# A change to a kernel

A Trainium2 kernel in raw Bass. Each change is traced through the code before it is run; then its result is given, and at the end why.

## The inputs

From the reference program:

~~~python
D_MODEL = 1024
BATCH = 1
SEQ = 512
DEPTH = 2
N_A_LAYERS = DEPTH // 2
N_B_LAYERS = DEPTH - N_A_LAYERS
D_FF = ((8 * D_MODEL // 3 + 255) // 256) * 256
N_FFN_PER_LAYER = 2
POOL_WINDOWS = (2, 4, 8, 16)
POOL_GROUPS = len(POOL_WINDOWS)
POOL_GROUP_DIM = D_MODEL // POOL_GROUPS
ATTN_GROUPS = ((128, 1), (512, 4), (2048, 16))
N_ATTN_GROUPS = len(ATTN_GROUPS)
HEAD_DIM = 64
HEADS_PER_GROUP = D_MODEL // (2 * HEAD_DIM)
QKV_WIDTH = N_ATTN_GROUPS * HEADS_PER_GROUP * HEAD_DIM
O_WIDTH = HEADS_PER_GROUP * HEAD_DIM
ROPE_THETA = 10000.0
N_NORMS_PER_LAYER = 6
RMS_EPS = 1e-6
NEG_BIG = -1e30
CTX_LEN = 256
GRID_W = 64
N_MIXERS = 4
GROUP_W = D_MODEL // N_MIXERS
D_MIX = GROUP_W * N_MIXERS
HG_DK = 64
HG_DV = 64
HG_HEADS = GROUP_W // HG_DV
HG_CHUNK = 64
GA_HEADS = GROUP_W // HEAD_DIM
GA_KV = GA_HEADS // 2
DF_V = 64
DF_QK = DF_V // 2
DF_HEADS = GROUP_W // DF_V
WN_HEADS = GROUP_W // HEAD_DIM
WN_KV = WN_HEADS // 2
WINDOW = 128
Q_BLOCK = 128
LN_EPS = 1e-5
def setup_inputs(seed=0):
    out = dict(first_inputs(seed))
    for name, value in second_inputs(seed + 1).items():
        if name != "x":
            out[name + "_2"] = value
    return out
def setup_inputs(seed=0):
    import zlib
    import numpy as np
    out = dict(_drawn_inputs(seed))
    spreads = {}
    factors = {'ctx_2': 8.0,
     'c_ctx_2': 4.564,
     'b_ada_2': 7.286,
     'hg_lb_logits_2': 8.0,
     'hg_norm_g_2': 8.0,
     'ga_q_norm_g_2': 8.0,
     'ga_k_norm_g_2': 8.0,
     'df_lambda_2': 8.0,
     'df_subln_g_2': 8.0,
     'wn_sink_2': 8.0}
    for name, (base, spread) in spreads.items():
        noise = np.random.default_rng([zlib.crc32(name.encode()), seed]).standard_normal(out[name].shape)
        drawn = base * np.exp(spread * noise) if base else spread * noise
        out[name] = __import__('jax').numpy.asarray(drawn.astype(out[name].dtype))
    for name, factor in factors.items():
        out[name] = (out[name] * factor).astype(out[name].dtype)
    return out
~~~

## The kernel

This version passes the check below. Parts that the changes do not touch are left out, as marked.

~~~python
import math
from contextlib import ExitStack, nullcontext
import numpy as np
import concourse.bass as bass
from concourse import mybir
from concourse.alu_op_type import AluOpType as ALU
F32 = mybir.dt.float32
F32R = mybir.dt.float32r
BF16 = mybir.dt.bfloat16
I32 = mybir.dt.int32
ACT = mybir.ActivationFunctionType
AX = mybir.AxisListType
# ... lines 13 to 15 left out
SEQ, CTX = 512, 256
# ... lines 17 to 20 left out
DEPTH = 2
EPS, LN_EPS = 1e-6, 1e-5
NEG = -1e30
HEAD = 64
A_WIN = (128, 128, 128)
A_DIL = (1, 4, 16)
A_HEADS = 8
GRID_W = 64
# ... lines 29 to 37 stand in the diff
NQ = TOK // P
LQ = SEQ // P
TILE = KC * P
RAW, SPLIT = 4, 2
PIECE = 2 * P
FOUR = 4 * P
GROUPS = DEPTH * 3 * D // FOUR
ADA_STAGES = (("pool",), ("ffn", 0, 1), ("ffn", 1, 0), ("dilated",), ("ffn", 1, 1))
# ... lines 46 to 59 left out
CON_WIDTHS = {"ident": P, "blk": P, "rot32": P, "invf": 1, "cnt": 4 * PAD, "sel": 4,
# ... lines 61 to 73 left out
def constants():
# ... lines 75 to 80 left out
        first = (d // 32) % 2 == 0
# ... lines 82 to 85 left out
    c["cnt"] = np.stack([np.broadcast_to(1.0 / np.minimum(np.arange(PAD) + 1, w), (P, PAD)) for w in POOL_WINDOWS], 1).reshape(P, -1)
# ... lines 87 to 94 left out
        first = ((p // h) % 2 == 0)[:, None]
# ... lines 96 to 148 left out
        for number, part in enumerate(FF_PARTS):
# ... lines 150 to 161 left out
        for what, m in POOL_TILES:
# ... lines 163 to 167 left out
        for hp, g, what in DILATED_TILES:
# ... lines 169 to 174 left out
        for what, a in MIXER_TILES:
# ... lines 176 to 200 left out
LOADED = [n for n, ada in enumerate(IS_ADA) if not ada]
# ... lines 202 to 215 left out
    before = [n for n in range(m) if (n in AHEAD) == (m in AHEAD) and (n in AHEAD or slot_of(n) == slot_of(m))]
# ... lines 217 to 224 left out
        e, step = b + 1, None
# ... lines 226 to 274 left out
        hp, g, what = fill
# ... lines 276 to 283 left out
        for _, (hp, g, what) in ends:
# ... lines 285 to 542 left out
        for step in some:
# ... lines 544 to 591 left out
        return first not in ("products", "step") or ("finish", ("i", SCANS[w // 2 % 2])) in steps
# ... lines 593 to 626 left out
    for number in range(2):
# ... lines 628 to 640 left out
        wait = 2 if a == 3 else 0
# ... lines 642 to 703 left out
    def take(self, name, k=1):
        at = self.n.get(name, 0)
        self.n[name] = at + k
        return at
# ... lines 708 to 714 left out
def build(nc, wts, par, con, tab, masks, levels, pos, x, ctx_in, out, spill, stop=None):
    ctx = ExitStack()
    with ctx:
        def sb(name, shape, dt=F32):
            return ctx.enter_context(nc.sbuf_tensor(name, shape, dt))
        def sem(name):
            return ctx.enter_context(nc.semaphore(name))
        raw = sb("raw", [P, RAW, TILE])
        wh = sb("wh", [P, SPLIT, TILE], F32R)
        wl = sb("wl", [P, SPLIT, TILE], F32R)
        xh = sb("xh", [P, KC, TOK], F32R)
        xl = sb("xl", [P, KC, TOK], F32R)
        ah = sb("ah", [P, KC * TOK], F32R)
# ... lines 728 to 741 left out
        rs = sb("rs", [P, SEQ])[:, :]
        ps = ctx.enter_context(nc.psum_tensor("ps", [P, 8, 512], F32))
        def weights_of(w, n, k, count=1):
            if n in AHEAD:
                return (xh if w is wh else xl)[:, k:k + count, SEQ:SEQ + P]
            return w[:, slot_of(n), k * P:(k + count) * P].rearrange("p (k c) -> p k c", c=P)
        def weight(w, n, k):
            return weights_of(w, n, k).rearrange("p k c -> p (k c)") if n not in AHEAD else (xh if w is wh else xl)[:, k, SEQ:SEQ + P]
# ... lines 750 to 775 left out
        pads = tb[:, 0:3 * (PAD + SEQ)].rearrange("p (s t) -> p s t", s=3)
        qkv1 = area(0, 12 * SEQ).rearrange("p (s w t) -> p s w t", s=4, w=3)
        fv3 = area(12 * SEQ, SEQ)
        pring3 = [area((13 + i) * SEQ, SEQ) for i in range(4)]
        lexp, rs_kv = area(17 * SEQ, SEQ), area(18 * SEQ, SEQ)
        mrow = lrow[:, 0:SEQ]
        cs1 = tb[:, 0:2 * SEQ].rearrange("p (s t) -> p s t", s=2)
        t1 = tb[:, 2 * SEQ:4 * SEQ].rearrange("p (s t) -> p s t", s=2)
        gains_in, ones_ready, const_in, cond_in = sem("gains_in"), sem("ones_ready"), sem("const_in"), sem("cond_in")
# ... lines 785 to 791 stand in the diff
        sq_ready, sq_used, rstd_ready = sem("sq_ready"), sem("sq_used"), sem("rstd_ready")
        act_own, dve_own = sem("act_own"), sem("dve_own")
        h0_out = sem("h0_out")
        d2p, d2a, a2d, a2p, p2d, p2a = (sem(n) for n in (
            "vector_to_tensor", "vector_to_scalar", "scalar_to_vector", "scalar_to_tensor",
            "tensor_to_vector", "tensor_to_scalar"))
        turns_full, turns_taken, roped, v_turned = sem("turns_full"), sem("turns_taken"), sem("roped"), sem("v_turned")
        s_full, max_ready, row_ready = sem("s_full"), sem("max_ready"), sem("row_ready")
        t_full, exps_ready, v_summed = sem("t_full"), sem("exps_ready"), sem("v_summed")
        rden_ready, o_taken = sem("rden_ready"), sem("o_taken")
        stored, tables_ready = sem("stored"), sem("tables_ready")
        ada_done = sem("ada_done")
        ada_taken = sem("ada_taken")
        sums_ready = sem("sums_ready")
        dist_ready, decay_ready, ops_ready = sem("dist_ready"), sem("decay_ready"), sem("ops_ready")
        turned, roped_hi = sem("turned"), sem("roped_hi")
        near_ready, far_ready, kdt_ready = sem("near_ready"), sem("far_ready"), sem("kdt_ready")
        step_full, state_ready = sem("step_full"), sem("state_ready")
        scores_full, negm_ready, scores_done = sem("scores_full"), sem("negm_ready"), sem("scores_done")
        scores_copied, table_in = sem("scores_copied"), sem("table_in")
        parts_ready, t0_ready, sq2_ready, head_rstd = sem("parts_ready"), sem("t0_ready"), sem("sq2_ready"), sem("head_rstd")
        fv_ready, v_ready, nlv_ready, aux_full, aux_done = sem("fv_ready"), sem("v_ready"), sem("nlv_ready"), sem("aux_full"), sem("aux_done")
        gate_in, gate_ready = sem("gate_in"), sem("gate_ready")
        den_given, shrink_in, shrunk, lnd_ready = sem("den_given"), sem("shrink_in"), sem("shrunk"), sem("lnd_ready")
        lcol_ready, lt_full, lrow_ready = sem("lcol_ready"), sem("lt_full"), sem("lrow_ready")
        st_full, exp_done, v_used, o_free = sem("st_full"), sem("exp_done"), sem("v_used"), sem("o_free")
        h_stored, h_back, q_silu, g_silu = sem("h_stored"), sem("h_back"), sem("q_silu"), sem("g_silu")
        i_in, i_turned, sv_ready, rms_in, rms_done = sem("i_in"), sem("i_turned"), sem("sv_ready"), sem("rms_in"), sem("rms_done")
        so_ready, so_turned, scan_out = sem("so_ready"), sem("so_turned"), sem("scan_out")
        sp_in, sp_done, sk_done = sem("sp_in"), sem("sp_done"), sem("sk_done")
        osq_ready, orms_full, orms_ready, orms_used = sem("osq_ready"), sem("orms_full"), sem("orms_ready"), sem("orms_used")
        late_full, late_taken = sem("late_full"), sem("late_taken")
        half_full, half_taken = sem("half_full"), sem("half_taken")
        block = ctx.enter_context(nc.Block())
# ... lines 826 to 832 stand in the diff
            return SEQ if layer == DEPTH - 1 and what in "qgm" else TOK
        PHASES = [("ffn", 0, 0), ("pool",), ("ffn", 0, 1), ("ffn", 1, 0), ("dilated",), ("ffn", 1, 1)]
        for layer in range(DEPTH):
            PHASES += [("ada", layer), ("mixers", layer), ("mix", layer)]
        PHASES = PHASES[:stop]
        H_TOTAL = KC * (1 + sum(p[0] in ("ffn", "pool", "dilated", "mix") for p in PHASES))
        t0, ta, tbuf = area(0, TOK), area(TOK, SEQ), area(TOK + SEQ, SEQ)
# ... lines 840 to 867 left out
        def of_unit(v, a, u, at=None):
            at, n = u["at"] if at is None else at, lanes_of(a)
# ... lines 870 to 957 left out
        def group_bank(g0, b):
            return (4 if g0 else 0) + b
        def pool_bank(m):
            return (m + 4) % 8
        def group_blocks(g0):
            return (0, 1, 2, 3) if g0 else (2, 3, 0, 1)
# ... lines 964 to 966 left out
        def _(sp):
# ... lines 968 to 978 left out
            for dst, src in ((cn[:, :], con), (area(0, NMASK), masks), (area(NMASK, NLEV), levels)):
                sp.dma_start(dst, src).then_inc(const_in, 16)
            sp.dma_start(hc[:, :, SEQ:TOK], ctx_in).then_inc(cond_in, 16)
            freed = {False: 0, True: 0}
            def load(n, src, slot_, i, per):
                ada = IS_ADA[n - RAW]
                sp.wait_ge(ada_done if ada else lo_done, i * per[ada] + (freed[ada] + 1))
                freed[ada] += 1
                sp.dma_start(raw[:, slot_, :], src).then_inc(raw_in[slot_], 16)
# ... lines 988 to 1007 left out
        def _(pool):
            c = Tally()
            def low_parts(n):
                for k in range(0, KC, PIECE // P):
                    src = raw[:, LOADED[n] % RAW, k * P:k * P + PIECE]
                    if n in AHEAD:
                        src = src.rearrange("p (k c) -> p k c", c=P)
# ... lines 1015 to 1018 left out
                ins.then_inc(lo_done, 1)
# ... lines 1020 to 1051 left out
            def mixers(layer):
                for step, *at in mixer_steps(layer):
# ... lines 1054 to 1058 left out
                    elif step == "rope":
# ... lines 1060 to 1062 left out
                        pool.tensor_tensor(lo[:, 0:SEQ], ta, hi[:, 0:SEQ].bitcast(F32), ALU.subtract).then_inc(parts_ready, 1)
            def add_square(k):
# ... lines 1065 to 1068 left out
                pool.tensor_tensor(sq_sum, sq_sum, sq[:, k % 2, :], ALU.add).then_inc(sq_used, 1)
            used = 2
            for name, *rest in PHASES:
# ... lines 1072 to 1083 left out
                if name == "pool":
                    c.take("part ready", KC)
                    def part_low(k):
                        pool.wait_ge(part_hi, c.take("part") + 1)
                        pool.tensor_tensor(alk(k), tt[:, k % 2, :], ahk(k).bitcast(F32), ALU.subtract).then_inc(a_ready, 1)
# ... lines 1089 to 1101 left out
        def _(act):
            c = Tally()
            def own(ins):
                c.take("own")
                ins.then_inc(act_own, 1)
                act.wait_ge(act_own, c.at("own"))
# ... lines 1108 to 1113 left out
            def hi(n):
                if n < NS:
                    at = LOADED[n]
                    act.wait_ge(raw_in[at % RAW], 16 * (at // RAW + 1))
                    src = raw[:, at % RAW, :]
                    if n in AHEAD:
                        act.activation(weights_of(wh, n, 0, KC), src.rearrange("p (k c) -> p k c", c=P), ACT.Copy).then_inc(hi_done, 1)
                    else:
                        act.activation(wh[:, slot_of(n), :], src, ACT.Copy).then_inc(hi_done, 1)
            def tile():
                n = c.take("tile")
                act.wait_ge(tile_done, n + 1)
                if n - 1 in ENTRIES:
                    return n
                if n in ENTRIES:
                    act.wait_ge(tile_done, n + 2)
                    hi(n + 3)
                for later in rounded_next(n):
                    hi(later)
                return n
# ... lines 1134 to 1136 left out
            def loop_tiles(n0, blocks, after):
                for b, times, step in even_runs(n0 + 2, blocks):
                    with turns(act, times) as i:
                        for j in range(4):
                            n = n0 + 4 * b + j
                            at = LOADED[n + 2]
                            act.wait_ge(tile_done, i * 4 + (n + 1))
                            act.wait_ge(raw_in[at % RAW], i * (16 * step // RAW) + 16 * (at // RAW + 1))
                            act.activation(wh[:, slot_of(n + 2), :], raw[:, at % RAW, :], ACT.Copy).then_inc(hi_done, 1)
# ... lines 1146 to 1155 left out
            def rstd(bank, to=None):
                own(act.activation(bank, bank, ACT.Ln, bias=eps_c, scale=1.0 / D))
                act.activation(bank if to is None else to, bank, ACT.Exp, scale=-0.5).then_inc(rstd_ready, 1)
# ... lines 1159 to 1186 left out
            def ffn(layer, i):
# ... lines 1188 to 1196 left out
                for number, part in enumerate(FF_PARTS):
# ... lines 1198 to 1220 left out
                    act.wait_ge(taken, n + 5)
                    f_square(m)
                f_rstd(rs if ("ffn", layer, i) == ADA_LOOP else None)
            def pool():
                h_parts("pool")
                c.take("x", KC)
                def part_high(k):
# ... lines 1228 to 1240 stand in the diff
                    act.wait_ge(taken, n + 5)
                    f_square(m)
                f_rstd()
                act.dma_start(t1[:, 1, :].bitcast(I32), pos).then_inc(cond_in, 16)
            def dilated():
                h_parts("dilated")
                def kv_high_parts():
# ... lines 1248 to 1318 left out
            def sums(w, stage):
# ... lines 1320 to 1458 left out
        def _(pe):
# ... lines 1460 to 1479 left out
            def whole(n, out_, kn, hi, lo, low_count, last_part=None):
# ... lines 1481 to 1483 left out
                pe.wait_ge(lo_done, low_count)
# ... lines 1485 to 1490 left out
            def quarter_terms(outs, n, part, kn, hi, lo, cols):
                terms = [(wh, x_, k) for k in range(kn) for x_ in (hi, lo)] + [(wl, hi, k) for k in range(kn)]
                for at in range(part * len(terms) // 4, (part + 1) * len(terms) // 4):
                    w, x_, k = terms[at]
                    if at == 2 * kn:
                        pe.wait_ge(lo_done, n + 1)
# ... lines 1497 to 1502 left out
            def tiles_loop(n0, times, kn, hi, lo, last_part):
                with pe.Fori(0, times) as i:
                    for j in range(4):
# ... lines 1506 to 1508 left out
                        whole(n, ps[:, n % 4, 0:SEQ], kn, hi, lo, i * 4 + (n + 1), last_part if j == 0 else None).then_inc(tile_done, 1)
            def chunks(k, kn, hi, lo, last_part=None):
                tiles_loop(c.take("tile", k // 4 * 4), k // 4, kn, hi, lo, last_part)
                for j in range(k % 4):
                    n = high_tile()
                    pe.wait_ge(taken, n + 1)
                    whole(n, ps[:, n % 4, 0:SEQ], kn, hi, lo, n + 1).then_inc(tile_done, 1)
            def tile():
                n = c.take("tile")
                pe.wait_ge(lo_done, n + 1)
                return n
# ... lines 1520 to 1534 left out
            def down_and_ada(part, last_part):
                n0, g0 = c.take("tile", KC), c.take("ada group", 2)
                with pe.Fori(0, 2) as i:
                    for j in range(4):
# ... lines 1539 to 1541 left out
                        whole(n, ps[:, n % 4, 0:SEQ], part, a_hi, a_lo, i * 4 + (n + 1), last_part if j == 0 else None).then_inc(tile_done, 1)
                        pe.wait_ge(raw_in[at % RAW], i * 32 + 16 * (at // RAW + 1))
                        if j == 0:
                            pe.wait_ge(ada_taken, i + (g0 + 1))
                        ada_tile(at, j, 6)
            def ada_beside(n0, k):
                at, j = LOADED[n0 + (2 if n0 in AHEAD else 1)] + 1 + k, k % GROUP_TILES
                pe.wait_ge(raw_in[at % RAW], 16 * (at // RAW + 1))
                if j == 0:
                    if k == 0:
                        pe.wait_ge(ada_taken, c.at("ada group") + 1)
                    c.take("ada group")
                ada_tile(at, j, 6 + k // GROUP_TILES)
            def turn_ada():
# ... lines 1556 to 1558 left out
                pe.wait_ge(ada_taken, c.at("ada group") + 1)
# ... lines 1560 to 1566 left out
            a_hi = lambda k, at: ahk(k)
            a_lo = lambda k, at: alk(k)
            def norm_sum(src, start, stop):
                pe.matmul(ps[:, 4 + (c.at("norm") - 1) % 2, :], ones, src, start=start, stop=stop).then_inc(sq_used, 1)
# ... lines 1571 to 1586 left out
            def first_two_tiles(tiles, with_squares=False, lag=0):
                n0, x0, h0_ = c.take("tile", 2), c.take("x", KC), c.take("part hi", KC)
                pe.wait_ge(lo_done, n0 + 1)
                def part(j, k):
                    bb, rr = tiles[j]
                    if j == 1 and k == 0:
                        pe.wait_ge(lo_done, n0 + 2)
                    ins = mm3([ps[:, b, 0:w] for b, (_, w) in zip(bb, rr)], n0 + j, k, m_hi, m_lo, rr, k == 0, k == KC - 1)
                    if k == KC - 1:
                        ins.then_inc(tile_done, 1)
                for k in range(KC + lag):
                    if k < KC:
# ... lines 1599 to 1605 left out
                        for out_, run_ in zip(outs, rr):
                            ins = pe.matmul(out_, weight(wh, n0, k), m_lo(k, run_), start=False, stop=k == KC - 1)
                        if k == KC - 1:
                            ins.then_inc(tile_done, 1)
# ... lines 1610 to 1618 left out
            def enter(banks_):
                n0, x0, h0_ = c.take("tile", len(banks_)), c.take("x", KC), c.take("part hi", KC)
                def third(k):
                    if k == 0:
                        pe.wait_ge(lo_done, n0 + 3)
                    high_low_weights(n0 + 2, banks_[2], k)
                    return low_chunk(n0 + 2, banks_[2], k)
                pe.wait_ge(lo_done, n0 + 1)
                for k in range(ADA_FIRST):
                    ada_beside(n0, k)
                for k in range(KC):
                    pe.wait_ge(part_hi, h0_ + k + 1)
                    high_low_weights(n0, banks_[0], k)
                    if k == 0:
                        pe.wait_ge(lo_done, n0 + 2)
# ... lines 1634 to 1641 left out
                    for j in range(2):
                        ins = low_chunk(n0 + j, banks_[j], k)
                        if k == KC - 1:
                            ins.then_inc(tile_done, 1)
                sum_squares()
                if len(banks_) == 3:
                    for k in range(KC - THIRD_LAG, KC):
                        ins = third(k)
                    ins.then_inc(tile_done, 1)
            def high_low_weights(n, bank, k):
                for w, first in ((wh, k == 0), (wl, False)):
                    pe.matmul(ps[:, bank, :], weight(w, n, k), x_hi(k, 0), start=first, stop=False)
            def low_chunk(n, bank, k):
                return pe.matmul(ps[:, bank, :], weight(wh, n, k), x_lo(k, 0), start=False, stop=k == KC - 1)
# ... lines 1656 to 1664 left out
            def ffn(layer, i):
# ... lines 1666 to 1670 left out
                for number, part in enumerate(FF_PARTS):
# ... lines 1672 to 1674 left out
                    if part != FF_PARTS[-1]:
                        if has_ada_loop(number, layer, i):
                            down_and_ada(part, last_part)
                        else:
                            chunks(KC, part, a_hi, a_lo, last_part)
                for m in range(KC):
# ... lines 1681 to 1684 left out
                    whole(n, ps[:, n % 4, :], part, a_hi, a_lo, n + 1, last_part if m == 0 else None).then_inc(tile_done, 1)
# ... lines 1686 to 1688 left out
            def pool():
                settle()
                first_two_chunks()
                a0, x0 = c.take("a", KC), c.take("x", KC)
                c.take("part hi", 2 * KC)
                for what, g0 in POOL_TILES[3:]:
                    n = high_tile()
                    if what == "in":
                        pe.wait_ge(taken, n + 1)
# ... lines 1698 to 1715 stand in the diff
                    n = high_tile()
                    for number, k in enumerate(order):
                        if m == 0:
                            pe.wait_ge(x_ready, x0 + number + 1)
                        high_terms([ps[:, pool_bank(m), :]], n, k, a_hi, a_lo, [0], number == 0)
                    pe.wait_ge(lo_done, n + 1)
                    for number, k in enumerate(order):
                        ins = low_term([ps[:, pool_bank(m), :]], n, k, a_hi, [0], number == KC - 1)
                    ins.then_inc(tile_done, 1)
                f_norm()
                turn_ada()
            def dilated():
                n0 = c.at("tile")
                rows_of = [slice(HEAD * h, HEAD * (h + 1)) for h in range(2)]
                def quarter(fill, part):
# ... lines 1731 to 1744 left out
                    hi, lo = (x_hi, x_lo) if what == "q" else (a_hi, a_lo)
                    if fill == (0, 0, "k"):
                        if part == 0:
                            pe.wait_ge(lo_done, n + 1)
# ... lines 1749 to 1752 left out
                    if part == 3:
                        ins.then_inc(tile_done, 1)
# ... lines 1755 to 1760 left out
                def finish(fill):
                    hp, g, what = fill
                    bank = turns_bank()
                    pe.wait_ge(taken, n0 + DILATED_TILES.index(fill) + 5)
                    if what == "v":
                        for i in range(LQ):
                            ins = pe.transpose(ps[:, bank, i * P:(i + 1) * P], fv3[:, i * P:(i + 1) * P], ident)
                    else:
                        ins = pe.matmul(ps[:, bank, :], const("rot32"), slot(hp, g, what), start=True, stop=True)
                    ins.then_inc(turns_full, 1)
                def scores(hp, u):
# ... lines 1772 to 1776 left out
                    for i in range(4):
# ... lines 1778 to 1780 left out
                        for lane, r in enumerate(rows_of):
# ... lines 1782 to 1792 left out
                def rows(hp, g):
                    bank = turns_bank()
                    pe.wait_ge(max_ready, c.at("dilated scores"))
                    for t in range(4):
                        ins = pe.transpose(ps[:, bank, t * P:(t + 1) * P], lexp[:, t * P:(t + 1) * P], ident)
# ... lines 1798 to 1853 left out
                for m in range(0, KC, 2):
                    n, bb = pair()
                    for b, k in [(b, k) for k in range(4) for b in range(2)] if m == 0 else [(b, k) for b in range(2) for k in range(4)]:
# ... lines 1857 to 1862 left out
                        if k == 3:
                            ins.then_inc(tile_done if b else half_full, 1)
                f_norm()
            def wide(hi, lo, n_tok=TOK):
# ... lines 1867 to 1870 left out
                ins.then_inc(tile_done, 1)
# ... lines 1872 to 1933 left out
            def mixers(layer):
# ... lines 1935 to 1938 left out
                def quarter(fill, part):
                    if fill in EARLY[:2]:
                        return
                    n, cols, bank = c.at("tile"), runs(tokens(fill[0], layer)), fill_bank(fill, layer)
# ... lines 1943 to 1951 left out
                    if part == 3:
                        ins.then_inc(tile_done, 1)
# ... lines 1954 to 2057 left out
            def mix(layer):
# ... lines 2059 to 2073 left out
                for m in range(KC):
                    n, late0 = c.at("tile"), c.take("late")
                    if m % 4 == 0:
                        pe.wait_ge(lo_done, n + 1)
# ... lines 2078 to 2088 left out
                    if m % 4 == 3:
                        ins.then_inc(tile_done, 1)
# ... lines 2091 to 2107 left out
        def _(dve):
            c = Tally()
            def own(ins):
                c.take("own")
                ins.then_inc(dve_own, 1)
                dve.wait_ge(dve_own, c.at("own"))
# ... lines 2114 to 2123 left out
            def tile():
                n = c.take("tile")
                dve.wait_ge(tile_done, n + 1)
                return n
            def took(ins, n):
                ins.then_inc(taken, 1)
                dve.wait_ge(taken, n + 5)
# ... lines 2131 to 2137 left out
            def modulated_low(k):
# ... lines 2139 to 2141 left out
                dve.tensor_tensor(xl[:, k, 0:TOK], x_slot(k), xh[:, k, 0:TOK].bitcast(F32), ALU.subtract).then_inc(x_ready, 1)
# ... lines 2143 to 2147 left out
            def add_square(m):
                n = c.take("sq")
                if 0 < m < KC - 1:
                    dve.wait_ge(sq_ready, n + 1)
                    dve.tensor_tensor(sq_sum, sq_sum, sq[:, n % 2, :], ALU.add).then_inc(sq_used, 1)
                    dve.wait_ge(sq_used, n)
            def x_low(k, gain):
                dve.wait_ge(part_hi, c.take("part hi") + 1)
                dve.scalar_tensor_tensor(xl[:, k, 0:SEQ], hc[:, k, 0:SEQ], gain(k), xh[:, k, 0:SEQ].bitcast(F32), ALU.mult, ALU.subtract).then_inc(x_ready, 1)
# ... lines 2157 to 2180 left out
            def down_loop(first, with_ada=False):
                n0 = c.take("tile", KC)
                with dve.Fori(0, KC // 4) as i:
                    for j in range(4):
                        n = n0 + j
                        dst = fo[:, bass.ds(i * 4 + j, 1), :].rearrange("p a t -> p (a t)")
                        src = ps[:, n % 4, :]
                        dve.wait_ge(tile_done, i * 4 + (n + 1))
                        if first:
                            dve.tensor_copy(dst, src).then_inc(taken, 1)
                        else:
                            dve.tensor_tensor(dst, dst, src, ALU.add).then_inc(taken, 1)
# ... lines 2193 to 2197 left out
                if with_ada:
                    c.take("ada group", 2)
                dve.wait_ge(taken, n0 + KC + 4)
            def gates_and_lambdas():
                own(dve.tensor_tensor(lt[:, 0:4], col("lb", 4, 4), col("lb", 0, 4), ALU.subtract))
# ... lines 2203 to 2206 left out
                own(dve.tensor_tensor(lnlb, lt[:, 0:4], lt[:, 8:12], ALU.subtract))
                own(dve.tensor_tensor(ln1lb, lt[:, 4:8], lt[:, 8:12], ALU.subtract))
                for l in range(DEPTH):
                    for a in range(2):
                        one = col("dfl", (l * 4 + 2 * a) * 32, 32)
                        own(dve.tensor_tensor(one, one, col("dfl", (l * 4 + 2 * a + 1) * 32, 32), ALU.mult))
                        own(dve.tensor_reduce(lt[:, 16 + 2 * l + a:17 + 2 * l + a], one, AX.X, ALU.add))
                signal(d2a, "d2a")
                get(a2d, "a2d")
                for l in range(DEPTH):
                    lam_init = 0.8 - 0.6 * math.exp(-0.3 * l)
                    own(dve.tensor_tensor(lamc[:, l:l + 1], lt[:, 17 + 2 * l:18 + 2 * l], lt[:, 16 + 2 * l:17 + 2 * l], ALU.subtract))
                    own(dve.tensor_scalar(lamc[:, l:l + 1], lamc[:, l:l + 1], -lam_init, None, ALU.add))
                    own(dve.tensor_scalar(col("dfg", l), col("dfg", l), 1.0 - lam_init, None, ALU.mult))
            def take_rows():
                for b in (6, 7):
                    g = c.take("ada group")
                    dve.wait_ge(ada_done, GROUP_TILES * (g + 1))
                    dve.tensor_copy(rows_of(g), ps[:, b, 0:FOUR // 2]).then_inc(ada_taken, 1)
            def ada_rows_in():
                get(p2d, "p2d")
                first, upto = c.at("ada turned"), c.at("ada group")
                m = c.take("ada turned", upto - first) * 4
                n = 4 * (upto - first)
                own(dve.tensor_tensor(ada_all[:, m:m + n, :], ps[:, 7, FOUR // 2:FOUR // 2 + 2 * n].rearrange("p (m s) -> p m s", s=2),
                                      col("bada", m, n).unsqueeze(2).to_broadcast([P, n, 2]), ALU.add))
            def ada_terms():
                ada_rows_in()
                own(dve.tensor_scalar(ada[:, :, KC:2 * KC, :], ada[:, :, KC:2 * KC, :], 1.0, None, ALU.add))
                for s in range(2):
                    shift, b = ada[:, 1, 0:KC, s], lt[:, 0:KC]
                    own(dve.tensor_tensor(b, col("lnb", 0, KC), ada[:, 1, KC:2 * KC, s], ALU.mult))
                    own(dve.tensor_tensor(shift, shift, b, ALU.add))
                own(dve.tensor_scalar(col("lnb", 0, KC), col("lnb", 0, KC), ALPHA, None, ALU.mult))
            def ffn_phase(layer, i):
# ... lines 2242 to 2250 left out
                for number, part in enumerate(FF_PARTS):
                    n0 = c.take("tile", 2 * part)
                    s0, o0, a0 = c.take("sil", part), c.take("own", 3 * part), c.take("a", part)
                    with dve.Fori(0, part // 2) as it:
                        for j in range(2):
                            hi = ah[:, bass.ds(it * (2 * SEQ) + j * SEQ, SEQ)]
                            lo = al[:, bass.ds(it * (2 * SEQ) + j * SEQ, SEQ)]
                            dve.wait_ge(tile_done, it * 4 + (n0 + 2 * j + 1))
                            dve.tensor_tensor(sil[:, j, :], ps[:, (n0 + 2 * j) % 4, :], r, ALU.mult).then_inc(taken, 1)
                            up = ps[:, (n0 + 2 * j + 1) % 4, :]
                            dve.wait_ge(tile_done, it * 4 + (n0 + 2 * j + 2))
# ... lines 2262 to 2267 left out
                            dve.tensor_tensor(lo, up, hi.bitcast(F32), ALU.subtract).then_inc(a_ready, 1)
# ... lines 2269 to 2273 left out
                for m in range(KC):
# ... lines 2275 to 2277 left out
                    took(dve.tensor_tensor(fo[:, m, :], fo[:, m, :], ps[:, n % 4, :], ALU.add), n)
                    if (layer, i) == (0, 1) and m < 6:
                        for part in ANGLE_PARTS[m]:
                            angles(part)
                add_square(KC - 1)
                if (layer, i) == (1, 0):
                    dve.wait_ge(h0_out, 32)
                add_f(norm_gain(layer, 4 * i + 1), *X_AFTER[layer, i])
# ... lines 2286 to 2298 stand in the diff
                                                           ahk(2 * m + b).bitcast(F32), ALU.mult, ALU.subtract)
                            ins.then_inc(x_ready, 1)
                        dve.wait_ge(x_ready, x0 + c.at("pool x") + 4)
# ... lines 2302 to 2333 stand in the diff
                        add_square(m - 1)
                    n = tile()
                    took(dve.tensor_copy(fo[:, m, :], ps[:, pool_bank(m), :]), n)
                add_square(KC - 1)
                add_f(norm_gain(0, 3), "ffn", 0, 1)
            def divide_round(t, u, v):
                own(dve.tensor_scalar(u, t, MAGIC, None, ALU.add))
                own(dve.tensor_scalar(v, u, MAGIC, None, ALU.subtract))
            def angles(m):
# ... lines 2343 to 2350 left out
                if part == 0:
                    own(dve.tensor_scalar(u, ang, 1.0 / (2 * math.pi), 0.25 if s == 0 else 0.0, ALU.mult, ALU.add))
                    divide_round(u, v, u)
                elif part == 1:
                    own(dve.scalar_tensor_tensor(v, u, -C1, ang, ALU.mult, ALU.add))
                    own(dve.scalar_tensor_tensor(v, u, -C2, v, ALU.mult, ALU.add))
                else:
                    own(dve.scalar_tensor_tensor(v, u, -C3, v, ALU.mult, ALU.add))
                    if s == 0:
                        own(dve.tensor_scalar(v, v, math.pi / 2, None, ALU.add))
                    give(dve.tensor_scalar(v, v, PI_IN, -PI_IN, ALU.min, ALU.max), d2a, "d2a")
            def dilated():
                n0 = c.at("tile")
                def take(hp, g, what):
                    before = 3 * hp + g - 4
                    if before >= 0 and what == "q":
                        dve.wait_ge(v_summed, before // 3 * 4 + UNITS_OF[before % 3][-1] + 1)
                    n = tile()
                    bank = ps[:, n % 2, :]
                    if what == "v":
                        took(dve.tensor_tensor(fv3.rearrange("p (r a) -> p r a", r=A_DIL[g]), by_class(bank, g), by_class(rs_kv, g), ALU.mult), n)
                        return
                    took(dve.tensor_tensor(slot(hp, g, what), bank, rs if what == "q" else rs_kv, ALU.mult), n)
                    own(dve.tensor_tensor(t1[:, 0, :], slot(hp, g, what), cs1[:, 0, :], ALU.mult))
                def finish(fill):
                    hp, g, what = fill
                    m = c.take("turns")
                    bank = ps[:, 2 + m % 2, :]
                    dve.wait_ge(turns_full, m + 1)
                    if what == "v":
                        dve.tensor_copy(slot(*fill), bank).then_inc(turns_taken, 1)
# ... lines 2382 to 2384 left out
                    dve.tensor_tensor(t1[:, 1, :], bank, cs1[:, 1, :], ALU.mult).then_inc(turns_taken, 1)
                    dve.wait_ge(turns_taken, m + 1)
                    dst = slot(*fill).rearrange("p (r a) -> p r a", r=A_DIL[g])
                    dve.tensor_tensor(dst, by_class(t1[:, 0, :], g), by_class(t1[:, 1, :], g), ALU.add).then_inc(roped, 1)
# ... lines 2389 to 2398 left out
                def rows(hp, g):
                    m = c.take("turns")
                    bank = ps[:, 2 + m % 2, :]
                    dve.wait_ge(turns_full, m + 1)
                    if g == 0:
                        ins = dve.tensor_copy(mrow, bank)
                    else:
                        z = by_class(mrow, g)
                        ins = dve.tensor_tensor(z, z.bitcast(F32), bank.rearrange("p (r a) -> p r a", r=A_DIL[g]), ALU.min)
# ... lines 2408 to 2417 left out
                def kv_low(*some):
                    for k in some:
                        dve.wait_ge(part_hi, c.take("part hi") + 1)
                        dve.scalar_tensor_tensor(alk(k), h0(k), col("kv", k), ahk(k).bitcast(F32), ALU.mult, ALU.subtract).then_inc(a_ready, 1)
# ... lines 2422 to 2473 left out
            def take(w, p):
                layer, hp, way, s, t, full, n = scan_of(w, p)
                dve.wait_ge(turned, s + 1)
                if full:
                    if s:
                        dve.wait_ge(step_full, s)
                    dve.tensor_tensor(scanned, ps[:, 6:8, 0:NSCAN], lev[:, way].unsqueeze(1).to_broadcast([P, 2, NSCAN]), ALU.mult).then_inc(far_ready, 1)
                    dve.wait_ge(far_ready, n + 1)
                    dve.tensor_reduce(lows, lowp, AX.X, ALU.add).then_inc(near_ready, 1)
                elif s:
                    dve.wait_ge(step_full, s)
                dve.tensor_copy(kdt, kd_bank).then_inc(kdt_ready, 1)
            def update(w, p):
                layer, hp, way, s, t, full, n = scan_of(w, p)
                dve.wait_ge(step_full, s + 1)
                if full:
                    dst = so[:, t * P:(t + 1) * P].rearrange("p (h d) -> p h d", h=2)
# ... lines 2491 to 2494 left out
                dve.scalar_tensor_tensor(state, state, sd[:, s % 4:s % 4 + 1], state_bank, ALU.mult, ALU.add).then_inc(state_ready, 1)
                dve.wait_ge(state_ready, s + w + 2)
            def sums(w, stage):
# ... lines 2498 to 2534 left out
            def scan_rms(layer, hp):
# ... lines 2536 to 2538 left out
                dve.tensor_reduce(hs_of(layer), t3, AX.X, ALU.add).then_inc(rms_in, 1)
# ... lines 2540 to 2557 left out
            def fill_take(a, layer, what):
                n_tok = tokens(what, layer)
                n = tile()
                src = banks(fill_bank((what, a), layer), n_tok)
# ... lines 2562 to 2626 left out
            def mixers(layer):
# ... lines 2628 to 2664 left out
                def shift(a):
# ... lines 2666 to 2668 left out
                    dve.tensor_tensor(shrink[:, near_], negm[:, near_], negm[:, ctx_], ALU.subtract).then_inc(shrink_in, 1)
                    if a in (0, 4):
                        own(dve.memset(lcol, 0.0))
                def math_(a):
# ... lines 2673 to 2680 left out
                    dve.tensor_tensor(den2[:, near_], den2[:, near_], shrink[:, near_], ALU.add).then_inc(den_given, 1)
# ... lines 2682 to 2690 left out
                    dve.tensor_tensor(to[:, :, :, 1], of(nr), of(hcol[:, 0:cols].bitcast(F32)), ALU.subtract).then_inc(lcol_ready, 1)
# ... lines 2692 to 2719 left out
                run_ = dict(quarter=quarter, finish=finish, rope=lambda f: rope(f[1], f[0]), scores=scores, shift=shift, math=math_, keep=keep, end=end, y=mixed, table_in=table, operands=operands, take=take, update=update,
                            sums=sums, rms=lambda hp: scan_rms(layer, hp), turn=lambda hp: turn(layer, hp), out=lambda hp: scan_end(layer, hp))
# ... lines 2722 to 2724 left out
            def mix(layer):
# ... lines 2726 to 2741 left out
                for k in range(KC):
                    hv = hc[:, k, :][:, 0:n]
                    c.take("d2a")
                    dve.scalar_tensor_tensor(hv, banks(4, n), -1.0 / D, hv, ALU.mult, ALU.add).then_inc(d2a, 1)
# ... lines 2746 to 2809 left out
~~~

## The check

Each version is built for the chip and then run in the instruction-level simulator with its race detector on. The run must end, and the outputs must be finite and agree with the reference within bounds. A version can fail by a data race, a semaphore race, a deadlock, NaN or inf, wrong values, a read of memory that it has not written, or a refusal by the build. The simulator fills memory that was never written with NaN and refuses most reads of bytes that still belong to an earlier tile.

## Change 1, to the kernel above

~~~diff
--- before.py
+++ after.py
@@ -29,9 +29,8 @@
 POOL_WINDOWS = (2, 4, 8, 16)
 PAD = 16
 X_AFTER = {(0, 0): ("pool",), (0, 1): ("ffn", 1, 0), (1, 0): ("dilated",), (1, 1): ("ada", 0)}
-LAST_IN = (0, 1)
 ANGLE_PARTS = ((0,), (1, 2), (3,), (4,), (5,), (6,))
-POOL_READY = {2: 6, 3: 2, 1: 6, 0: 8}
+POOL_READY = {2: 4, 3: 2, 1: 6, 0: 8}
 POOL_TILES = [("in", 6), ("in", 7), ("in", 4), ("in", 5), ("in", 2), ("in", 3), ("in", 0), ("in", 1), ("group", 2), ("group", 0)]
 LEVELS = 7
 ALPHA = (2.0 * DEPTH) ** 0.25
@@ -785,7 +784,7 @@
         x_in = [sem(f"x_in{k}") for k in range(KC)]
         raw_in = [sem(f"raw_in{s}") for s in range(RAW)]
         hi_done, lo_done = sem("hi_done"), sem("lo_done")
-        tile_done = sem("tile_done")
+        tile_done, group_done = sem("tile_done"), sem("group_done")
         taken = sem("taken")
         sil_ready, a_ready, x_ready, h_ready = sem("sil_ready"), sem("a_ready"), sem("x_ready"), sem("h_ready")
         part_ready, part_hi = sem("part_ready"), sem("part_hi")
@@ -826,7 +825,6 @@
         def runs(n):
             return [(0, SEQ), (SEQ, CTX)] if n == TOK else [(0, n)]
         flat = ps[:, :, :].rearrange("p b n -> p (b n)")
-        bank_pads = flat[:, 4 * 512:4 * 512 + 3 * (PAD + SEQ)].rearrange("p (s t) -> p s t", s=3)
         def banks(b, n):
             return flat[:, b * 512:b * 512 + n]
         def tokens(what, layer):
@@ -1228,13 +1226,18 @@
                     act.wait_ge(part_ready, c.take("part") + 1)
                     act.activation(ahk(k), tt[:, k % 2, :], ACT.Copy).then_inc(part_hi, 1)
                 for number, (what, m) in enumerate(POOL_TILES):
-                    tile()
+                    if what == "in":
+                        tile()
                     if number == 0:
                         h_rstd("pool")
                     for k in pool_parts_after(number):
                         part_high(k)
                     if what == "group":
-                        for b in group_blocks(m):
+                        for place, b in enumerate(group_blocks(m)):
+                            if place == 0:
+                                act.wait_ge(group_done, c.take("group") + 1)
+                            if place == 2:
+                                tile()
                             act.activation(ahk(2 * m + b), ps[:, group_bank(m, b), :], ACT.Copy, scale=col("pscale", 2 * m + b)).then_inc(part_hi, 1)
                 for m in range(KC):
                     n = tile()
@@ -1698,18 +1701,17 @@
                         whole(n, ps[:, n % 4, :], KC, x_hi, x_lo, n + 1).then_inc(tile_done, 1)
                         continue
                     pe.wait_ge(taken, n + (3 if g0 == 0 else 1))
-                    for b in group_blocks(g0):
+                    pe.wait_ge(lo_done, n + 1)
+                    for number, b in enumerate(group_blocks(g0)):
                         g, m = g0 + b // 2, b % 2
                         if m == 0:
                             pe.wait_ge(a_ready, a0 + POOL_READY[g])
                         for k in range(2):
-                            for x_, first in ((a_hi, k == 0), (a_lo, False)):
-                                pe.matmul(ps[:, group_bank(g0, b), :], weight(wh, n, (b // 2) * 4 + m * 2 + k), x_(2 * g + k, 0), start=first, stop=False)
-                    pe.wait_ge(lo_done, n + 1)
-                    for b in group_blocks(g0):
-                        g, m = g0 + b // 2, b % 2
-                        for k in range(2):
-                            ins = pe.matmul(ps[:, group_bank(g0, b), :], weight(wl, n, (b // 2) * 4 + m * 2 + k), a_hi(2 * g + k, 0), start=False, stop=k == 1)
+                            for w, x_ in ((wh, a_hi), (wh, a_lo), (wl, a_hi)):
+                                ins = pe.matmul(ps[:, group_bank(g0, b), :], weight(w, n, (b // 2) * 4 + m * 2 + k), x_(2 * g + k, 0),
+                                                start=k == 0 and x_ is a_hi and w is wh, stop=k == 1 and w is wl)
+                        if number == 1:
+                            ins.then_inc(group_done, 1)
                     ins.then_inc(tile_done, 1)
                 order = [2 * g0 + b for what, g0 in POOL_TILES if what == "group" for b in group_blocks(g0)]
                 for m in range(KC):
@@ -2286,13 +2288,12 @@
             def pool():
                 own(dve.memset(pads[:, :, 0:PAD], 0.0))
                 wait_rs()
-                own(dve.memset(bank_pads[:, :, 0:PAD], 0.0))
                 c.take("a", KC)
                 x0, a0, number = c.take("x", KC), c.at("a") - KC, 0
                 part0 = c.take("part ready", KC)
                 for what, m in POOL_TILES:
-                    n = tile()
                     if what == "group":
+                        c.take("tile")
                         for b in group_blocks(m):
                             dve.wait_ge(part_hi, c.take("part hi") + 1)
                             ins = dve.scalar_tensor_tensor(alk(2 * m + b), ps[:, group_bank(m, b), :], col("pscale", 2 * m + b),
@@ -2302,32 +2303,25 @@
                         c.take("pool x", 4)
                         dve.sem_inc(taken, 1)
                         continue
+                    n = tile()
                     w = POOL_WINDOWS[m // 2]
-                    in_bank = m not in LAST_IN
+                    bank, u = ps[:, n % 4, :], pads[:, 0, PAD:]
                     dve.wait_ge(part_ready, part0 + number)
-                    if in_bank:
-                        dve.tensor_tensor(bank_pads[:, 0, PAD:], ps[:, n % 4, :], rs, ALU.mult)
-                    took(dve.tensor_tensor(pads[:, 0, PAD:], ps[:, n % 4, :], rs, ALU.mult), n)
-                    step, src = 1, 0
-                    while step < w:
-                        dst = 1 if src != 1 else 2
-                        shifted = pads[:, src, PAD - step:PAD + SEQ - step]
-                        if in_bank:
-                            if 2 * step < w:
-                                dve.tensor_tensor(pads[:, dst, PAD:], bank_pads[:, src, PAD:], shifted, ALU.add)
-                            own(dve.tensor_tensor(bank_pads[:, dst, PAD:], bank_pads[:, src, PAD:], shifted, ALU.add))
-                        else:
-                            own(dve.tensor_tensor(pads[:, dst, PAD:], pads[:, src, PAD:], shifted, ALU.add))
-                        src, step = dst, 2 * step
+                    dve.tensor_tensor(u, bank, rs, ALU.mult)
+                    own(dve.tensor_tensor(bank, bank, rs, ALU.mult))
+                    shifted = pads[:, 0, PAD - (w if w > 2 else 1):][:, 0:SEQ]
+                    if w > 2:
+                        own(dve.tensor_tensor_scan(bank, bank, shifted, 0.0, ALU.add, ALU.subtract))
+                    else:
+                        own(dve.tensor_tensor(bank, bank, shifted, ALU.add))
                     t = tt[:, m % 2, :]
                     if number >= 2:
                         dve.wait_ge(a_ready, a0 + number - 1)
                     number += 1
                     c.take("part hi")
-                    sums = (bank_pads if in_bank else pads)[:, src, :]
-                    own(dve.scalar_tensor_tensor(t[:, PAD:], sums[:, 2 * PAD:], 1.0 / w, pads[:, 0, 2 * PAD:], ALU.mult, ALU.subtract))
+                    own(dve.scalar_tensor_tensor(t[:, PAD:], bank[:, PAD:], 1.0 / w, pads[:, 0, 2 * PAD:], ALU.mult, ALU.subtract))
                     cnt = const("cnt")[:, (m // 2) * PAD:(m // 2 + 1) * PAD]
-                    own(dve.tensor_tensor(t[:, 0:PAD], sums[:, PAD:2 * PAD], cnt, ALU.mult))
+                    took(dve.tensor_tensor(t[:, 0:PAD], bank[:, 0:PAD], cnt, ALU.mult), n)
                     dve.tensor_tensor(t[:, 0:PAD], t[:, 0:PAD], pads[:, 0, PAD:2 * PAD], ALU.subtract).then_inc(part_ready, 1)
                 for m in range(KC):
                     if m:
~~~

### Trace

1. Hunks in order.
- `LAST_IN` goes; `POOL_READY[2]` changes from 6 to 4 (a_ready).
- New semaphore `group_done`.
- `bank_pads`, an alias of banks 4 to 7, goes.
- Scalar pool: `tile()` runs first only for "in" tiles. A group waits `group_done` at place 0 and calls `tile()` at place 2.
- Tensor pool: the lo_done wait moves ahead of the blocks, the three products of each block run together, and `group_done` is incremented after the second block.
- Vector pool: the bank_pads memset goes; groups take the tile number without waiting.
- Vector pool window sums: the doubling adds become an in-place scan in bank `n % 4`, and `took` moves to the last read of the bank.

2. Threshold 4. `POOL_TILES` takes m = 6, 7, 4, 5, 2, 3, 0, 1, and each part raises a_ready once. Parts 6, 7 give 2; parts 4, 5 give 4; parts 2, 3 give 6; parts 0, 1 give 8. Group 2 with `group_blocks(2)` = (0,1,2,3) has b = 0, 1 reading g = 2, that is k = 4, 5, so 4 suffices. b = 2, 3 reads k = 6, 7, ready at 2. Group 0 has blocks (2,3,0,1): g = 1 needs 6 and g = 0 needs 8. Did the old 6 protect anything else? It kept the tensor engine out of banks 4 to 7 while `bank_pads` served m = 2, 3. That buffer no longer exists.

3. Who else uses banks 4 to 7 before group 2 writes? The norm bank is consumed in producing `rs`, which the vector engine awaits in `wait_rs()`. The ada rows sit in banks 6 and 7, and the line calling `take_rows` is not printed. The old code wrote bank_pads through bank 7's first 48 columns straight after `wait_rs()`, so those rows had to be out by then. The new group 2 follows a_ready 4, which follows vector part_ready, which follows `wait_rs()`. The chain closes it.

4. Banks 0 to 3. Let the in tiles be n0..n0+7; `taken` starts 4 ahead. In tile n0+4 waits `taken >= n0+5`, so tile n0 is taken. The vector engine now increments only at `took(dve.tensor_tensor(t[:, 0:PAD], bank[:, 0:PAD], cnt, ...), n)`. The last line after it reads only `t` and `pads`. The earlier `t[:, PAD:]` read of the bank is closed by `own`. Group 0, n = n0+9, waits `n + 3` = n0+12, which is 4 + 8 takes: all in banks are free. Group 2 waits n0+9 and writes banks 4 to 7, disjoint from the vector engine's banks 0 to 3.

5. Early handover. At number == 1 the inc sits on the final matmul of b = 1. Matmuls complete in program order (the Trainium skill, "TensorE: Matmul & The Clock Gate"), so banks 4, 5 are complete and ah/al 4, 5 are fully read. The scalar engine then writes ahk(4), ahk(5) from banks 4, 5, while the tensor engine reads k = 6, 7 and writes banks 6, 7. Place 2 calls `tile()`, which waits for the whole tile before ahk(6). For group 0 the first pair is b = 2, 3: banks 2, 3, inputs k = 2, 3, outputs ahk(2), ahk(3). The second pair waits for `tile()`. The same indices match.

6. The vector engine dropped its tile wait for groups. It still does `dve.wait_ge(part_hi, ...)` per block, and the scalar conversion increments part_hi after reading that bank under group_done or tile_done. The alk(4) write is thus after the tensor reads of alk(4). Counter "part hi" takes 8 for in parts and 8 for groups, as before. `c.take("tile")` keeps the number in step, and `sem_inc(taken, 1)` remains.

7. Could the moved waits form a cycle? The lo_done wait for n0+8 needs low parts whose wl slot was freed by tile n0+5, with hi produced three tiles ahead. Group 2's own matmuls signal only group_done and tile_done, so nothing earlier than its low weights can depend on them. On the scalar queue, number 8 now runs any remaining `part_high` before `tile()`. Those wait part_ready, whose last instance needs a_ready a0+6. Would the gpsimd queue put low weights n0+10 ahead of part 5? In the old code hi(n0+10) followed tile n0+7, as it does now, and the change leaves the gpsimd queue's order as it was. Parts 0 and 1 must be high by number 8 in the old code too, since group 0 needs 8. After them come, on the scalar queue, group_done 1, then tile n0+8, hi(n0+11), then group_done 2. No cycle appears. The bodies of `pool_parts_after` and `rounded_next` are not printed.

8. group_done: increments come from one engine, two in total; waits are for 1 and 2. They arrive in program order, so value 1 is always group 2's.

9. Window arithmetic. u = pads[PAD:], bank = the same product. For w = 4, shifted starts at 12 and gives u[t-4]; scan state = bank[t] + state - u[t-4]. At t = 0 this is u0; t = 4 gives u1+..+u4; t = 511 gives four terms. For w = 16, shifted starts at 0, length 512 of 528, the first 16 from the memset zeros. For w = 2, the start is 15 and a plain add gives u[t]+u[t-1]. Then bank[:, 16:] against pads[32:] is 496 wide into t[16:], and the head uses cnt with 16 columns. Positions match the old sums. Drift over 512 fp32 steps is of rounding size, small against normalised values.

10. Operand rules. The scan has one PSUM input (bank) and one SBUF input (pads), fp32 output to PSUM. "PSUM — Partial Sum Buffer" allows one PSUM tensor input and four-byte writes, so this is legal. In place, each element is read before its own position is written. The next matmul opens with start, so engine-written data and the bits do not leak in.

11. Same-engine hazards. `dve.tensor_tensor(u, bank, rs)` has no wait, then `own(... bank, bank, rs)` overwrites what the first reads. Can the write overtake? The skill's VectorE queue is strict FIFO and the next op does not start until the pipe empties; its warning concerns read-after-write. The scan reads u after `own` of the second instruction, so one operation plus a semaphore stand between. u's overwrite of the prior tile's pads follows `dve.wait_ge(part_ready, part0 + number)`. The final subtract reads t after `took` waits n+5.

12. Product order. Start is true only for k = 0, wh, a_hi; stop for k = 1, wl. There are six products per bank, one group open per bank, and wl is guarded by the earlier lo_done wait.

13. Weighing: no certain fault appears. The riskiest new access is the scalar engine's write of ahk(4), ahk(5) during group 2, closed by `ins.then_inc(group_done, 1)` after the second block. Remaining doubt lies in the unwaited read then write of the bank on one queue and in the unprinted schedules. The forecast is a pass.

Verdict before the run: it passes the check (chance of passing: 83 in 100).

### Result

The version passed the check.

## Why change 1 passed

A near version failed with a data race:

~~~text
RaceCondition: Single-core race (core 0)
WRITE(ah) without proper synchronization with prior op READ(ah) which is PE instruction #1828, but this WRITE is only synchronized with PE instructions through #1825.
Prior Instruction I-7306 :  PE Matmult out=[dt.float32@ps_set+2560:[[4096, 128], [1, 512]]] in=[dt.float32r@ah_set+2048:[[6144, 128], [1, 512]], dt.float32r@wl_set+1280:[[2048, 128], [1, 128]]] start_tensor_calc=False stop_tensor_calc=False tile_size=(128, 128) tile_position=(0, 0) 
[cut]
~~~

From that version to this one:

~~~diff
--- before.py
+++ after.py
@@ -785,5 +785,5 @@
         raw_in = [sem(f"raw_in{s}") for s in range(RAW)]
         hi_done, lo_done = sem("hi_done"), sem("lo_done")
-        tile_done, block_done = sem("tile_done"), sem("block_done")
+        tile_done, group_done = sem("tile_done"), sem("group_done")
         taken = sem("taken")
         sil_ready, a_ready, x_ready, h_ready = sem("sil_ready"), sem("a_ready"), sem("x_ready"), sem("h_ready")
@@ -1235,7 +1235,7 @@
                     if what == "group":
                         for place, b in enumerate(group_blocks(m)):
-                            if place < 3:
-                                act.wait_ge(block_done, c.take("block") + 1)
-                            else:
+                            if place == 0:
+                                act.wait_ge(group_done, c.take("group") + 1)
+                            if place == 2:
                                 tile()
                             act.activation(ahk(2 * m + b), ps[:, group_bank(m, b), :], ACT.Copy, scale=col("pscale", 2 * m + b)).then_inc(part_hi, 1)
@@ -1711,6 +1711,6 @@
                                 ins = pe.matmul(ps[:, group_bank(g0, b), :], weight(w, n, (b // 2) * 4 + m * 2 + k), x_(2 * g + k, 0),
                                                 start=k == 0 and x_ is a_hi and w is wh, stop=k == 1 and w is wl)
-                        if number < 3:
-                            ins.then_inc(block_done, 1)
+                        if number == 1:
+                            ins.then_inc(group_done, 1)
                     ins.then_inc(tile_done, 1)
                 order = [2 * g0 + b for what, g0 in POOL_TILES if what == "group" for b in group_blocks(g0)]
~~~

Each pair of output blocks shares its inputs. In group 2, b = 0 and b = 1 both have g = 2, so both read parts 4 and 5. The scalar engine writes its results into those same places, `ahk(2 * m + b)`. The weakest point is therefore its first write of part 4, made before the whole tile is done. It is kept right by `if number == 1:` / `ins.then_inc(group_done, 1)`, matched by the wait at place 0; `tile()` at place 2 covers parts 6 and 7.

The near version signalled after each of the first three blocks, and the scalar engine wrote part 4 after block 0. The message fits this. Output `ps_set+2560` is 5 x 512, bank 5, so b = 1. Input `ah_set+2048` is 4 x 512, likely part 4. The weight chunk, 1280 = 1024 + 2 x 128 if the slot is 1, matches m = 1, k = 0. PE #1828 is then the third product of block 1, and #1825 the last of block 0. The message does not print the writing instruction; it is likely the activation into `ahk(4)`.

The rule comes from the code: an input part may be overwritten only after both blocks that read it. The message confirms it.

The trace in hindsight. The forecast was right. Step 5 decided it: banks 4 and 5 and both input parts are finished at `group_done`.

Step 3 is false in "through bank 7's first 48 columns straight after `wait_rs()`": the memset touched 16 columns each in banks 4, 5 and 6. Bank 7's 48 columns came later, through row 2 of the doubling.

Step 11 is false in "the next op does not start until the pipe empties": the Trainium skill's VectorE page adds that a next op that is not held starts earlier.

The pass settles, for the simulator, the unwaited read then write of the bank, the scan's rounding, and the hang doubt of step 7. The chip is not run. Step 3 rested on the body of `wait_rs` and the call of `take_rows`, both left out, and step 7 on the left-out bodies of `pool_parts_after` and `rounded_next`.

To carry over. When a signal is moved from the end of a tile to the end of a block, and its waiter overwrites the inputs in place, list every block that reads each input and check that the signal follows the last of them, not only the block whose output is consumed.
